# A change to a kernel

A Trainium2 kernel in Tile for eight cores. Each change is traced through the code before it is run; then its result is given, and at the end why.

## The reference

~~~python
import jax, jax.numpy as jnp
from jax import lax
import numpy as np
D_MODEL = 1024
BATCH = 1
SEQ = 2048
DEPTH = 1
POOL_WINDOWS = (2, 4, 8, 16)
POOL_GROUPS = len(POOL_WINDOWS)
POOL_GROUP_DIM = D_MODEL // 8
POOL_WIDTH = POOL_GROUPS * POOL_GROUP_DIM
HGRN_HEAD_DIM = 128
HGRN_HEADS = D_MODEL // HGRN_HEAD_DIM
HGRN_WIDTH = HGRN_HEADS * HGRN_HEAD_DIM
CHUNK = 64
NORM_EPS = 1e-6
IN_SIZES = (POOL_WIDTH, POOL_WIDTH, HGRN_WIDTH, HGRN_WIDTH, HGRN_WIDTH, HGRN_WIDTH, D_MODEL, D_MODEL)
IN_WIDTH = sum(IN_SIZES)
kernel_name = "hybrid_pool_hgrn2_gated_block"
def rms_norm(x, g):
    xf = x.astype(jnp.float32)
    y = xf * lax.rsqrt(jnp.mean(xf * xf, axis=-1, keepdims=True) + NORM_EPS)
    return (y * g.astype(jnp.float32)).astype(x.dtype)
def multiscale_pool(u):
    b, s, _ = u.shape
    uf = u.astype(jnp.float32)
    csum = lax.cumsum(uf, axis=1)
    pos = jnp.arange(s, dtype=jnp.float32) + 1.0
    outs = []
    for gi, w in enumerate(POOL_WINDOWS):
        sl = slice(gi * POOL_GROUP_DIM, (gi + 1) * POOL_GROUP_DIM)
        cg = csum[:, :, sl]
        prev = jnp.pad(cg, ((0, 0), (w, 0), (0, 0)))[:, :s]
        count = jnp.minimum(pos, float(w))[None, :, None]
        outs.append((cg - prev) / count - uf[:, :, sl])
    return jnp.stack(outs, axis=2)
def _hgrn2_chunk_step(state, inp):
    q, k, v, logf = inp
    cum = jnp.cumsum(logf, axis=2)
    o_inter = jnp.einsum('bhtk,bhkv->bhtv', q * jnp.exp(cum), state)
    c = q.shape[2]
    causal = jnp.tril(jnp.ones((c, c), dtype=bool))[:, :, None]
    diff = cum[:, :, :, None, :] - cum[:, :, None, :, :]
    decay = jnp.where(causal, jnp.exp(jnp.minimum(diff, 0.0)), 0.0)
    scores = jnp.sum(q[:, :, :, None, :] * k[:, :, None, :, :] * decay, axis=-1)
    o = o_inter + jnp.einsum('bhts,bhsv->bhtv', scores, v)
    last = cum[:, :, -1:, :]
    new_state = (jnp.exp(last[:, :, 0, :])[..., None] * state
                 + jnp.einsum('bhsk,bhsv->bhkv', k * jnp.exp(last - cum), v))
    return new_state, o
def hgrn2(q, k, v, logf):
    b, s, h, dk = q.shape
    n = s // CHUNK
    def to_chunks(t):
        return t.reshape(b, n, CHUNK, h, t.shape[-1]).transpose(1, 0, 3, 2, 4)
    state0 = jnp.zeros((b, h, dk, v.shape[-1]), jnp.float32)
    _, o = lax.scan(_hgrn2_chunk_step, state0,
                    (to_chunks(q), to_chunks(k), to_chunks(v), to_chunks(logf)))
    return o.transpose(1, 0, 3, 2, 4).reshape(b, s, h, v.shape[-1])
def setup_float32(seed: int = 0) -> dict:
    key = jax.random.key(0)
    ks = jax.random.split(key, 16)
    L, D = DEPTH, D_MODEL
    nrm = jax.random.normal
    return {
        "x": nrm(ks[0], (BATCH, SEQ, D), jnp.float32),
        "c": nrm(ks[1], (BATCH, D), jnp.float32),
        "w_ada": nrm(ks[2], (L, D, 3 * D), jnp.float32) * (0.5 * D ** -0.5),
        "b_ada": nrm(ks[3], (L, 3 * D), jnp.float32) * 0.02,
        "g_pre": 1.0 + 0.02 * nrm(ks[4], (L, D), jnp.float32),
        "g_post": 1.0 + 0.02 * nrm(ks[5], (L, D), jnp.float32),
        "w_in": nrm(ks[6], (L, D, IN_WIDTH), jnp.float32) * D ** -0.5,
        "pool_w": nrm(ks[7], (L, POOL_GROUPS, POOL_GROUP_DIM, POOL_GROUP_DIM), jnp.float32) * POOL_GROUP_DIM ** -0.5,
        "pool_scale": 1.0 + 0.02 * nrm(ks[8], (L, POOL_WIDTH), jnp.float32),
        "lb_logits": nrm(ks[9], (L, HGRN_WIDTH), jnp.float32),
        "hgrn_norm_g": 1.0 + 0.02 * nrm(ks[10], (L, HGRN_HEAD_DIM), jnp.float32),
        "w_pool_o": nrm(ks[11], (L, POOL_WIDTH, D), jnp.float32) * POOL_WIDTH ** -0.5,
        "w_hgrn_o": nrm(ks[12], (L, HGRN_WIDTH, D), jnp.float32) * HGRN_WIDTH ** -0.5,
        "w_out": nrm(ks[13], (L, D, D), jnp.float32) * D ** -0.5,
    }
def reference_float32(x, c, w_ada, b_ada, g_pre, g_post, w_in, pool_w, pool_scale, lb_logits,
              hgrn_norm_g, w_pool_o, w_hgrn_o, w_out):
    b, s, d = x.shape
    p = jax.nn.softmax(lb_logits.astype(jnp.float32), axis=0)
    lower_bounds = jnp.cumsum(p, axis=0) - p[0:1]
    split_idx = np.cumsum(IN_SIZES)[:-1].tolist()
    c_act = jax.nn.silu(c)
    for l in range(DEPTH):
        ada = c_act @ w_ada[l] + b_ada[l]
        shift, scale, gate = jnp.split(ada[:, None, :], 3, axis=-1)
        h = rms_norm(x, g_pre[l]) * (1.0 + scale) + shift
        (pv, pg, hq, hf, hi, hg, mg_pool, mg_hgrn) = jnp.split(h @ w_in[l], split_idx, axis=-1)
        pooled = multiscale_pool(pv)
        pooled = jnp.einsum('bsgc,gcd->bsgd', pooled, pool_w[l].astype(jnp.float32))
        pooled = pooled.reshape(b, s, POOL_WIDTH) * pool_scale[l]
        branch_a = (pooled.astype(x.dtype) * jax.nn.silu(pg)) @ w_pool_o[l]
        shp = (b, s, HGRN_HEADS, HGRN_HEAD_DIM)
        lb = jnp.clip(lower_bounds[l], 0.0, 1.0).reshape(HGRN_HEADS, HGRN_HEAD_DIM)
        zf = hf.astype(jnp.float32).reshape(shp)
        f = lb + (1.0 - lb) * jax.nn.sigmoid(zf)
        logf = jnp.log(jnp.maximum(f, 1e-30))
        k = 1.0 - f
        q = jax.nn.silu(hq.astype(jnp.float32)).reshape(shp)
        v = hi.astype(jnp.float32).reshape(shp)
        o = hgrn2(q, k, v, logf)
        o = rms_norm(o, hgrn_norm_g[l]).astype(x.dtype).reshape(b, s, HGRN_WIDTH)
        branch_b = (o * jax.nn.silu(hg)) @ w_hgrn_o[l]
        merged = jax.nn.sigmoid(mg_pool) * branch_a + jax.nn.sigmoid(mg_hgrn) * branch_b
        y = merged @ w_out[l]
        x = x + gate * rms_norm(y, g_post[l])
    return x
_drawn_inputs = setup_float32
def setup_float32(seed=0):
    import zlib
    import numpy as np
    out = dict(_drawn_inputs(seed))
    spreads = {}
    factors = {'g_pre': 6.838, 'g_post': 22.411, 'pool_scale': 26.62, 'hgrn_norm_g': 64.0}
    for name, (base, spread) in spreads.items():
        noise = np.random.default_rng([zlib.crc32(name.encode()), seed]).standard_normal(out[name].shape)
        drawn = base * np.exp(spread * noise) if base else spread * noise
        out[name] = __import__('jax').numpy.asarray(drawn.astype(out[name].dtype))
    for name, factor in factors.items():
        out[name] = (out[name] * factor).astype(out[name].dtype)
    return out
def setup_inputs():
    return {k: jnp.asarray(v).astype(jnp.bfloat16) for k, v in setup_float32(0).items()}
def reference(**inputs):
    out = reference_float32(**{k: v.astype(jnp.float32) for k, v in inputs.items()})
    return jax.tree.map(lambda v: v.astype(jnp.bfloat16), out)
~~~

## The kernel

This version passes the check below.

~~~python
import ml_dtypes
import numpy as np
import concourse.bass as bass
from concourse import mybir
from concourse.libnrt import PhysicalAddress, get_dma_mask_from_physical, logical_to_physical_core_id
BF = mybir.dt.bfloat16
F32 = mybir.dt.float32
U8 = mybir.dt.uint8
ACT = mybir.ActivationFunctionType
OP = mybir.AluOpType
NCORE = 8
D = 1024
KT = 8
P = 128
HALF = 1024
HALO = 16
EPS = 1e-6
WINDOWS = (2, 4, 8, 16)
MASKED = (1, 2, 4, 8)
def input_shard_spec():
    m = ("core_a", "core_b", "hbm")
    return {"w_ada": (None, m, None), "c": (None, m)}
def _level_masks():
    out = np.zeros((P, len(MASKED), 8, 64), np.uint8)
    s = np.arange(P)[:, None]
    r = np.arange(64)[None, :]
    for i, b in enumerate(MASKED):
        t = (r // b) * 2 * b + b + r % b
        m = (s // (2 * b) == t // (2 * b)) & (s % (2 * b) < b)
        out[:, i, :, :] = m[:, None, :]
    return out.reshape(P, -1)
def _same_token(m, dtype):
    i = np.arange(P)
    return (i[:, None] % m == i[None, :] % m).astype(dtype)
def _core_table():
    tab = np.zeros((NCORE, 4 * HALO + 2), np.float32)
    for r in range(NCORE):
        pos = r * P + np.arange(HALO) + 1.0
        for g, w in enumerate(WINDOWS):
            tab[r, g * HALO : (g + 1) * HALO] = 1.0 / np.minimum(pos, w)
        tab[r, 64] = 0.0 if r == 0 else 1.0
        tab[r, 65] = 1.0
    return tab
def kernel(tc, ins, outs):
    nc = tc.nc
    V, S, G, T = nc.vector, nc.scalar, nc.gpsimd, nc.tensor
    out = outs[0]
    ident_d = nc.inline_tensor(np.eye(P, dtype=np.float32).astype(ml_dtypes.bfloat16), name="ident_bf")
    mask_d = nc.inline_tensor(_level_masks(), name="lvl_masks")
    pair_d = nc.inline_tensor(_same_token(64, ml_dtypes.bfloat16), name="same_token")
    quad_d = nc.inline_tensor(_same_token(32, np.float32), name="same_token4")
    tab_d = nc.inline_tensor(_core_table(), name="core_tab")
    pid = nc.sync.partition_id()
    import contextlib
    with contextlib.ExitStack() as es:
        cst = es.enter_context(tc.sbuf_pool(name="cst", bufs=1))
        wp = es.enter_context(tc.sbuf_pool(name="wp", bufs=1))
        hp = es.enter_context(tc.sbuf_pool(name="hp", bufs=1))
        wk = es.enter_context(tc.sbuf_pool(name="wk", bufs=2))
        pmm = es.enter_context(tc.psum_pool(name="pmm", bufs=3))
        ptr = es.enter_context(tc.psum_pool(name="ptr", bufs=2))
        psc = es.enter_context(tc.psum_pool(name="psc", bufs=2))
        po = es.enter_context(tc.psum_pool(name="po", bufs=1))
        hand = {mybir.EngineType.PE, mybir.EngineType.SP, mybir.EngineType.Activation}
        start = contextlib.ExitStack()
        start.enter_context(tc.manual_schedule(engines=hand | {mybir.EngineType.Pool, mybir.EngineType.DVE}))
        x = ins["x"]
        w_in = ins["w_in"]
        xo = cst.tile([P, 2, D], BF, name="xo")
        xh = cst.tile([2 * HALO, D], BF, name="xh")
        crow = cst.tile([1, P], BF, name="crow")
        rows = cst.tile([48, P], BF, name="rows")
        ident = cst.tile([P, P], BF, name="ident")
        masks = cst.tile([P, 4, 512], U8, name="masks")
        tab = cst.tile([P, 66], F32, name="tab")
        mhalf = cst.tile([P, 8], F32, name="mhalf")
        epsb = cst.tile([P, 1], F32, name="epsb")
        pair = cst.tile([P, P], BF, name="pair")
        quad = cst.tile([P, P], F32, name="quad")
        gp4 = cst.tile([P, 256], BF, name="gp4")
        gp2 = cst.tile([P, 512], BF, name="gp2")
        wada = wp.tile([P, 3 * D], BF, name="wada", tag="w8", bufs=6)
        wh = wp.tile([P, KT, 4, P], BF, name="wh")
        wmg = [wp.tile([P, KT, 512], BF, name=f"wmg{i}", tag="w8", bufs=6) for i in range(4)]
        wpv = wp.tile([P, KT, 512], BF, name="wpv", tag="w8", bufs=6)
        wpg = wp.tile([P, KT, 512], BF, name="wpg", tag="w8", bufs=6)
        poolw = wp.tile([P, 4, P], BF, name="poolw")
        wpo = wp.tile([P, 4, D], BF, name="wpo", tag="w8", bufs=6)
        hall = [hp.tile([P, NCORE, KT, P], BF, name=f"hall{h}", tag="h16", bufs=2) for h in range(2)]
        dma = nc.sync.dma_start
        gdma = nc.gpsimd.dma_start
        def after(inst, on):
            tc.add_manual_dep(
                inst.ins,
                on.ins.name,
                mybir.DependencyInfo(mybir.DependencyClass.Sync, mybir.DependencyReason.DATA),
                reason="load order",
            )
            return inst
        def wcols(lo, n):
            return w_in[0, :, lo : lo + n].rearrange("(k p) n -> p k n", p=P)
        def load_wh(j, lo=0, hi=KT):
            src = w_in[0, lo * P : hi * P, bass.ds(pid * P + 1024 * (j + 1), P)]
            return dma(out=wh[:, lo:hi, j, :], in_=src.rearrange("(k p) n -> p k n", p=P))
        nc.scalar.dma_start(out=ident[:], in_=ident_d[:, :])
        dma(out=crow[:], in_=ins["c"][:, :])
        for i in range(2):
            dma(out=wada[:, i * D : (i + 1) * D], in_=ins["w_ada"][0, :, i * D : (i + 1) * D])
        dma(out=xo[:, 0, :], in_=x[0, bass.ds(pid * P, P), :])
        dma(out=xo[:, 1, :], in_=x[0, bass.ds(pid * P + HALF, P), :])
        dma(out=xh[0:HALO, :], in_=x[0, bass.ds((pid * P + 2 * HALF - HALO) % (2 * HALF), HALO), :])
        dma(out=xh[HALO:, :], in_=x[0, bass.ds(pid * P + HALF - HALO, HALO), :])
        load_wh(1, 0, 4)
        G.memset(mhalf[:], -0.5)
        G.memset(epsb[:], EPS)
        gdma(out=rows[0:8, :], in_=ins["g_pre"].rearrange("a (k p) -> (a k) p", p=P))
        gdma(out=rows[8:16, :], in_=ins["g_post"].rearrange("a (k p) -> (a k) p", p=P))
        gdma(out=rows[16:20, :], in_=ins["pool_scale"].rearrange("a (k p) -> (a k) p", p=P))
        gdma(out=rows[20:21, :], in_=ins["hgrn_norm_g"][:, :])
        gdma(out=rows[21:45, :], in_=ins["b_ada"].rearrange("a (k p) -> (a k) p", p=P))
        ada_own = [cst.tile([P, n], F32, name=f"ada_own{n}") for n in (16, 8)]
        adab = cst.tile([P, NCORE + 1, 16], F32, name="adab")
        adac = [adab[:, 0:NCORE, :], cst.tile([P, NCORE, 8], F32, name="adac8")[:]]
        hts2 = hp.tile([P, 2, KT, P], BF, name="hts2")
        hts = [hts2[:, h] for h in range(2)]
        hpl = hp.tile([P, KT, 2 * P + 2 * HALO], BF, name="hpl")
        hth = hpl[:, :, 2 * P :]
        og = [hp.tile([P, NCORE, P], BF, name=f"og{h}") for h in range(2)]
        ogr = [hp.tile([P, NCORE, P], BF, name=f"ogr{h}") for h in range(2)]
        ces = contextlib.ExitStack()
        coll = ces.enter_context(
            tc.collective(
                replica_groups=[list(range(NCORE))],
                shared_outs=[adac[0], adac[1], hall[0][:], hall[1][:], ogr[0][:], ogr[1][:]],
                sems=8,
            )
        )
        sem = coll.sems
        srcs = [xo[:, 0, :], xo[:, 1, :], xh[:]]
        ss = cst.tile([P, 4], F32, name="ss")
        rs = cst.tile([P, 3], F32, name="rs")
        xp = {}
        ON_ACT = (2, 3, 5, 7)
        def square(i):
            n = P if i < 2 else 2 * HALO
            sq = wk.tile([P, D], BF, name="sq", tag="tmp", bufs=4)
            if i == 0:
                S.activation(sq[:, 0:512], srcs[0][:, 0:512], ACT.Square, scale=1.0 / 32, accum_out=ss[:, 0:1])
                V.tensor_tensor_reduce(
                    sq[:, 512:], srcs[0][:, 512:], srcs[0][:, 512:], 1.0 / D, EPS, OP.mult, OP.add, accum_out=ss[:, 3:4]
                )
                return
            S.activation(sq[0:n, :], srcs[i], ACT.Square, scale=1.0 / 32, accum_out=ss[0:n, i : i + 1])
        def rstd(i):
            if i < 2:
                S.activation(rs[:, i : i + 1], ss[:, i : i + 1], ACT.Sqrt, bias=epsb[:] if i else ss[:, 3:4])
                return
            V.tensor_scalar_add(rs[:, i : i + 1], ss[:, i : i + 1], EPS)
            G.tensor_tensor(rs[:, i : i + 1], rs[:, i : i + 1], mhalf[:, 0:1], OP.pow)
        def normed(i):
            n = P if i < 2 else 2 * HALO
            xn = wk.tile([P, D], BF, name="xn", tag="tmp", bufs=4)
            pools = (ptr, ptr, pmm, pmm) if i == 0 else (psc, psc) if i == 1 else (ptr, ptr)
            tags = {id(ptr): "tr", id(pmm): "mm", id(psc): "sc"}
            ts = [pl.tile([P, 4, n], BF, name="xp", tag=tags[id(pl)]) for pl in pools]
            for a in range(2):
                V.tensor_scalar(xn[0:n, a * 512 : a * 512 + 512], srcs[i][0:n, a * 512 : a * 512 + 512], rs[0:n, i : i + 1], None, OP.mult)
                for k in ((0, 1, 2, 3), (4, 6, 5, 7))[a]:
                    on_act = k in ON_ACT
                    xp[i, k] = ts[on_act + (2 * a if i == 0 else 0)][:, 2 * a + (k % 2 if a == 0 else (k - 4) // 2), :]
                    T.transpose(xp[i, k], xn[0:n, k * P : (k + 1) * P], ident[0:n, 0:n])
        def modulate(i, ks):
            dst = hts[i] if i < 2 else hth
            for k in ks:
                src = xp[i, k]
                if k in ON_ACT:
                    S.activation(dst[:, k, :], src, ACT.Identity, bias=sh[:, k : k + 1], scale=am[:, k : k + 1])
                else:
                    V.tensor_scalar(dst[:, k, :], src, am[:, k : k + 1], sh[:, k : k + 1], OP.mult, OP.add)
        def spread(h, part, sg_):
            inc = coll.remote_dma_broadcast_einops(hall[h][:, :, part, :], hts[h][:, part, :], remote_sem=sg_, repeat="R p k f -> S p R k f")
            coll.wait_inc(sg_, inc, acquire=[hall[h][:, :, part, :]])
        wz = gp2
        G.memset(wz[:], 0.0)
        wt = po.tile([P, 512], F32, name="wt", tag="o")
        def spin(n, m=512):
            for _ in range(n):
                T.matmul(wt[:, 0:m], wz[:, 0:P], wz[:, 0:m], start=True, stop=True)
        V.memset(ss[:], 1.0)
        ccp = ptr.tile([P, 2], BF, name="ccp", tag="tr")
        T.transpose(ccp[:, 0:1], crow[:], ident[0:1, 0:1])
        ccol = cst.tile([P, 1], F32, name="ccol")
        V.tensor_copy(ccol[:], ccp[:, 0:1])
        csig = cst.tile([P, 1], F32, name="csig")
        S.activation(csig[:], ccol[:], ACT.Sigmoid)
        warmup = cst.tile([P, 2], BF, name="warmup")
        S.activation(warmup[:, 0:1], csig[:], ACT.Sqrt)
        cact = cst.tile([P, 1], BF, name="cact")
        V.tensor_mul(cact[:], ccol[:], csig[:])
        adap = psc.tile([P, 24], F32, name="adap", tag="sc")
        def ada_part(i, adap):
            lo, n = ((0, 16), (16, 8))[i]
            for j in range(lo, lo + n):
                T.matmul(adap[:, j : j + 1], wada[:, j * P : (j + 1) * P], cact[:], start=True, stop=True)
            return V.tensor_copy(ada_own[i][:], adap[:, lo : lo + n])
        def ada_share(i):
            inc = coll.remote_dma_broadcast_einops(adac[i], ada_own[i][:], remote_sem=sem[(0, 7)[i]], repeat="R p j -> S p R j")
            coll.wait_inc(sem[(0, 7)[i]], inc, acquire=[adac[i]])
        ada_done = ada_part(0, adap)
        spin(2)
        ada_share(0)
        square(0)
        rstd(0)
        square(1)
        rstd(1)
        for i in range(2):
            after(dma(out=wmg[0][:, :, i * 256 : (i + 1) * 256], in_=wcols(5120 + 256 * i, 256)), ada_done)
        load_wh(1, 4, 8)
        colp = pmm.tile([P, 48], BF, name="colp", tag="mm")
        T.transpose(colp[:, 0:45], rows[0:45, :], ident[0:45, 0:45])
        cols = cst.tile([P, 48], F32, name="cols")
        V.tensor_copy(cols[:, 0:45], colp[:, 0:45])
        V.tensor_copy(adab[:, 8, 0:8], colp[:, 21:29])
        V.tensor_scalar_add(adab[:, 8, 8:16], colp[:, 29:37], 1.0)
        spin(3)
        V.reciprocal(rs[:, 0:1], rs[:, 0:1])
        normed(0)
        adaf = cst.tile([P, 24], F32, name="adaf")
        V.tensor_reduce(adaf[:, 0:16], adab[:].rearrange("p r j -> p j r"), op=OP.add, axis=mybir.AxisListType.X)
        sh = adaf
        am = cst.tile([P, 8], F32, name="am")
        V.tensor_mul(am[:], adaf[:, 8:16], cols[:, 0:8])
        V.reciprocal(rs[:, 1:2], rs[:, 1:2])
        modulate(0, range(0, 4))
        spread(0, slice(0, 4), sem[1])
        modulate(0, range(4, 6))
        spread(0, slice(4, 6), sem[5])
        modulate(0, range(6, 8))
        spread(0, slice(6, 8), sem[6])
        S.activation(warmup[:, 1:2], am[:, 0:1], ACT.Sigmoid)
        mark = cst.tile([P, 1], BF, name="mark")
        begun = V.tensor_copy(mark[:], hts[0][:, 7, 0:1])
        after(load_wh(0), begun)
        load_wh(2)
        load_wh(3)
        dma(out=wada[:, 2 * D :], in_=ins["w_ada"][0, :, 2 * D :])
        gates = hp.tile([P, 16, 2, P], BF, name="gates")
        halves = {}
        READY = (0, 2, 1, 3, 4, 5, 6, 7)
        def gate_half(h, pair_):
            if pair_ == 0:
                halves[h] = [
                    pmm.tile([P, 2, P], F32, name="mg", tag="mm"),
                    (pmm if h else po).tile([P, 2, P], F32, name="mg", tag="mm" if h else "o"),
                ]
            for k in READY:
                for i in range(2):
                    m = 2 * pair_ + i
                    T.matmul(halves[h][i][:, pair_, :], wmg[0][:, k, m * P : (m + 1) * P], hts[h][:, k, :], start=k == 0, stop=k == KT - 1)
            if pair_ == 1:
                for i in range(2):
                    S.activation(gates[:, i:4:2, h, :], halves[h][i][:], ACT.Sigmoid)
        def gate_group(i, j):
            mg = pmm.tile([P, 2, 2, P], F32, name="mg", tag="mm")
            for m in range(2):
                for k in range(KT):
                    T.matmul(mg[:, m], wmg[i][:, k, (2 * j + m) * P : (2 * j + m + 1) * P], hts2[:, :, k, :], start=k == 0, stop=k == KT - 1)
            lo = 4 * i + 2 * j
            S.activation(gates[:, lo : lo + 2], mg[:], ACT.Sigmoid)
        gate_half(0, 0)
        normed(1)
        modulate(1, range(8))
        square(2)
        gate_half(0, 1)
        gate_half(1, 0)
        gate_half(1, 1)
        rstd(2)
        normed(2)
        modulate(2, range(8))
        dma(out=masks[:], in_=mask_d[:, :].rearrange("p (l n) -> p l n", l=4))
        dma(out=tab[:], in_=tab_d[bass.ds(pid, 1), :].partition_broadcast(P))
        hold = cst.tile([P, 1], BF, name="hold")
        for h in range(2):
            V.tensor_copy(hpl[:, :, h * P : (h + 1) * P], hts[h])
        held = G.tensor_copy(hold[:], hth[:, 0, 0:1])
        spread(1, slice(0, KT), sem[2])
        after(dma(out=wpv[:], in_=wcols(0, 512)), held)
        dma(out=wmg[1][:], in_=wcols(5632, 512))
        dma(out=poolw[:], in_=ins["pool_w"][0].rearrange("g c d -> c g d"))
        dma(out=wmg[2][:], in_=wcols(6144, 512))
        dma(out=wpg[:], in_=wcols(512, 512))
        dma(out=wmg[3][:], in_=wcols(6656, 512))
        dma(out=wpo[:], in_=ins["w_pool_o"][0].rearrange("(k p) n -> p k n", p=P))
        start.close()
        late = contextlib.ExitStack()
        late.enter_context(tc.manual_schedule(engines=hand))
        gpb = cst.tile([P, D], BF, name="gpb")
        class Head:
            pass
        CL = 2
        def chunks(tl, n):
            return tl[:, n * 512 : (n + 1) * 512].rearrange("p (g t c) -> p g c t", t=P, c=CL)
        def by_group(ps):
            return ps[:].rearrange("p (g c) t -> p g c t", c=CL)
        def chunk(tl, cc):
            return tl[:].rearrange("p (g t c) -> p g t c", t=P, c=CL)[:, cc // CL, :, cc % CL]
        def head_tiles(h):
            s = Head()
            s.h = h
            s.zf = {}
            s.q0 = wk.tile([P, HALF], BF, name="q0")
            s.qs = wk.tile([P, HALF], BF, name="qs")
            s.ks = wk.tile([P, HALF], BF, name="ks")
            s.ff = wk.tile([P, HALF], F32, name="ff")
            s.fb = wk.tile([P, HALF], BF, name="fb")
            s.vt = wk.tile([P, 8, P], BF, name="vt")
            s.sg = wk.tile([P, 8, P], BF, name="sg")
            return s
        def zf_part(s, n, ks):
            if ks[0] == 0:
                s.zf[n] = pmm.tile([P, 4, P], F32, name="zf", tag="mm")
            for k in ks:
                T.matmul(s.zf[n][:], wh[:, k, 1, :], hall[s.h][:, 4 * n : 4 * n + 4, k, :], start=k == 0, stop=k == KT - 1)
        def zf_group(s, n, ks=range(KT)):
            zf_part(s, n, ks)
            zf = s.zf[n]
            ms = slice(512 * n, 512 * n + 512)
            S.activation(chunks(s.ff, n), by_group(zf), ACT.Sigmoid)
            S.activation(chunks(s.ks, n), by_group(zf), ACT.Sigmoid, scale=-1.0)
            V.tensor_scalar_max(s.fb[:, ms], s.ff[:, ms], 1e-30)
            G.tensor_scalar_max(s.ff[:, ms], s.ff[:, ms], 1e-30)
            if n == 1:
                s.tf = [s.ff]
                s.tb = [s.fb]
                b = 2
                while b <= P:
                    tv = s.tf[-1][:].rearrange("p (n two c) -> p n two c", two=2, c=CL)
                    tn = wk.tile([P, HALF // b], F32, name=f"t{b}", bufs=1)
                    G.tensor_tensor(tn[:].rearrange("p (n c) -> p n c", c=CL), tv[:, :, 0, :], tv[:, :, 1, :], OP.mult)
                    s.tf.append(tn)
                    b *= 2
        def zq_group(s, n):
            zq = pmm.tile([P, 4, P], F32, name="zq", tag="mm")
            for k in range(KT):
                T.matmul(zq[:], wh[:, k, 0, :], hall[s.h][:, 4 * n : 4 * n + 4, k, :], start=k == 0, stop=k == KT - 1)
            sgq = wk.tile([P, 4, P], F32, name="sgq", tag="tmp", bufs=4)
            S.activation(sgq[:], zq[:], ACT.Sigmoid)
            V.tensor_mul(chunks(s.q0, n), by_group(zq), by_group(sgq))
            if n == 1:
                V.tensor_mul(s.qs[:], s.q0[:], s.fb[:])
        def zv_group(s, c2):
            zv = pmm.tile([P, 2, 256], F32, name="zv", tag="mm")
            for j in range(2):
                for k in range(KT):
                    T.matmul(zv[:, j, :], hall[s.h][:, 2 * c2 + j, k, :], wh[:, k, 2:4, :], start=k == 0, stop=k == KT - 1)
            S.copy(s.vt[:, 2 * c2 : 2 * c2 + 2, :], zv[:, :, 0:P])
            sgg = wk.tile([P, 2, P], F32, name="sgg")
            S.activation(sgg[:], zv[:, :, P:], ACT.Sigmoid)
            zg = wk.tile([P, 2, P], F32, name="zg")
            S.copy(zg[:], zv[:, :, P:])
            G.tensor_mul(s.sg[:, 2 * c2 : 2 * c2 + 2, :], zg[:], sgg[:])
        carry = [None]
        def attention(s):
            h = s.h
            sc = wk.tile([P, 8, P], BF, name="sc")
            scf = sc[:].rearrange("p c t -> p (c t)")
            for n in range(2):
                p0 = psc.tile([P, 4, P], F32, name="p0", tag="sc")
                for c in range(4):
                    T.matmul(p0[:, c, :], chunk(s.ks, 4 * n + c), chunk(s.q0, 4 * n + c), start=True, stop=True)
                V.tensor_mul(sc[:, 4 * n : 4 * n + 4, :], p0[:], ident[:].unsqueeze(1).to_broadcast([P, 4, P]))
            yield
            b = 1
            li = 0
            while b <= 64:
                m = P // (2 * b)
                mm = m * 8 // CL
                pl = psc.tile([P, 8, 64], F32, name="pl", tag="sc")
                for c in range(8):
                    qv = chunk(s.qs, c).rearrange("p (n two b) -> p n two b", two=2, b=b)[:, :, 1, :]
                    T.matmul(pl[:, c, :], chunk(s.ks, c), qv, start=True, stop=True)
                if b < 64:
                    tb = wk.tile([P, HALF // (2 * b)], BF, name=f"tb{2 * b}", bufs=1)
                    S.copy(tb[:], s.tf[li + 1][:])
                    s.tb.append(tb)
                tv = s.tb[li][:].rearrange("p (n two c) -> p n two c", two=2, c=CL)
                qv = s.qs[:].rearrange("p (n two b c) -> p n two b c", two=2, b=b, c=CL)[:, :, 1]
                kv = s.ks[:].rearrange("p (n two b c) -> p n two b c", two=2, b=b, c=CL)[:, :, 0]
                V.tensor_mul(qv, qv, tv[:, :, 0:1, :].to_broadcast([P, mm, b, CL]))
                V.tensor_mul(kv, kv, tv[:, :, 1:2, :].to_broadcast([P, mm, b, CL]))
                if b <= 8:
                    dst = scf.rearrange("p (n two b) -> p n two b", two=2, b=b)[:, :, 1, :]
                    plv = pl[:].rearrange("p c (n b) -> p (c n) b", b=b)
                    V.copy_predicated(dst, masks[:, li, :].rearrange("p (n b) -> p n b", b=b), plv)
                else:
                    for i in range(m):
                        lo = 2 * b * i
                        S.copy(sc[lo : lo + b, :, lo + b : lo + 2 * b], pl[lo : lo + b, :, b * i : b * i + b])
                b *= 2
                li += 1
                yield
            kp = ptr.tile([P, 8, P], BF, name="kp", tag="tr")
            for c in range(8):
                T.transpose(kp[:, c, :], chunk(s.ks, c), ident[:])
            kt = wk.tile([P, 8, P], BF, name="kt", bufs=1)
            S.copy(kt[:], kp[:])
            yield
            sb = wk.tile([P, 8, P], BF, name="sb", bufs=1)
            last = s.tf[-1]
            for n in range(2):
                ds = ptr.tile([P, 4, P], F32, name="ds", tag="tr")
                for c in range(4):
                    T.matmul(ds[:, c, :], kt[:, 4 * n + c, :], s.vt[:, 4 * n + c, :], start=True, stop=True)
                for c in range(4):
                    cc = 4 * n + c
                    if carry[0] is not None:
                        G.tensor_copy(sb[:, cc, :], carry[0][:])
                    sf = wk.tile([P, P], F32, name="sf", bufs=4)
                    if carry[0] is None:
                        V.tensor_copy(sf[:], ds[:, c, :])
                    else:
                        V.scalar_tensor_tensor(sf[:], carry[0][:], last[:, cc : cc + 1], ds[:, c, :], OP.mult, OP.add)
                    carry[0] = sf
            yield
            so = cst.tile([P, 8], F32, name=f"so{h}")
            yield
            for n in range(2):
                op = (po if n == 0 else ptr).tile([P, 4, P], F32, name="op", tag="o" if n == 0 else "tr")
                for c in range(4):
                    cc = 4 * n + c
                    inter = not (h == 0 and cc == 0)
                    T.matmul(op[:, c, :], sc[:, cc, :], s.vt[:, cc, :], start=True, stop=not inter)
                    if inter:
                        T.matmul(op[:, c, :], chunk(s.qs, cc), sb[:, cc, :], start=False, stop=True)
                osq = wk.tile([P, 4, P], BF, name="osq", tag="tmp", bufs=4)
                for c in range(4):
                    cc = 4 * n + c
                    S.activation(osq[:, c, :], op[:, c, :], ACT.Square, scale=P**-0.5, accum_out=so[:, cc : cc + 1])
                sn = slice(4 * n, 4 * n + 4)
                G.tensor_scalar_add(so[:, sn], so[:, sn], EPS)
                G.tensor_tensor(so[:, sn], so[:, sn], mhalf[:, 0:4], OP.pow)
                yield
                yield
                on = wk.tile([P, 4, P], F32, name="on", tag="tmp", bufs=4)
                for c in range(4):
                    S.activation(on[:, c, :], op[:, c, :], ACT.Copy, scale=so[:, 4 * n + c : 4 * n + c + 1])
                G.tensor_mul(og[h][:, sn, :], on[:], s.sg[:, sn, :])
            if h == 0:
                ada_share(1)
            inc = coll.remote_dma_broadcast_einops(ogr[h][:], og[h][:], remote_sem=sem[3 + h], rearrange="R p S v -> S p R v")
            coll.wait_inc(sem[3 + h], inc, acquire=[ogr[h][:]])
        pa = hp.tile([P, 4, 2 * P], BF, name="pa")
        seg = HALO + P
        pst = {}
        def pool_v(g):
            w = WINDOWS[g]
            pv = pmm.tile([P, 512], F32, name="pv", tag="mm")
            gs = slice(g * P, (g + 1) * P)
            for k in range(KT):
                T.matmul(pv[:, 0 : 2 * P + 2 * HALO], wpv[:, k, gs], hpl[:, k, :], start=k == 0, stop=k == KT - 1)
            u = wk.tile([P, 2, seg], F32, name="u")
            V.tensor_copy(u[:, :, HALO:], pv[:, 0:256].rearrange("p (h t) -> p h t", h=2))
            V.tensor_mul(
                u[:, :, 0:HALO],
                pv[:, 256 : 256 + 2 * HALO].rearrange("p (h t) -> p h t", h=2),
                tab[:, 64:66].unsqueeze(2).to_broadcast([P, 2, HALO]),
            )
            cur = u
            st = 1
            while st < w:
                nx = wk.tile([P, 2, seg], F32, name=f"ws{st}", tag="ws")
                lo = 2 * st - 1
                V.tensor_tensor(nx[:, :, lo:], cur[:, :, lo:], cur[:, :, lo - st : seg - st], OP.add)
                cur = nx
                st *= 2
            pl_ = wk.tile([P, 1, HALO], F32, name="pl_")
            V.tensor_tensor(pl_[:, 0, 0:HALO], cur[:, 0, HALO : 2 * HALO], tab[:, g * HALO : (g + 1) * HALO], OP.mult)
            pb = wk.tile([P, 2, P], BF, name="pb")
            V.scalar_tensor_tensor(pb[:], cur[:, :, HALO:], 1.0 / w, u[:, :, HALO:], OP.mult, OP.subtract)
            V.tensor_sub(pb[:, 0, 0:HALO], pl_[:, 0, 0:HALO], u[:, 0, HALO : 2 * HALO])
            pst[g] = pb
        def pool_g(g):
            gs = slice(g * P, (g + 1) * P)
            pg = pmm.tile([P, 2, P], F32, name="pg", tag="mm")
            for k in range(KT):
                T.matmul(pg[:], wpg[:, k, gs], hts2[:, :, k, :], start=k == 0, stop=k == KT - 1)
            sp = wk.tile([P, 2, P], F32, name="sp")
            S.activation(sp[:], pg[:], ACT.Sigmoid)
            V.tensor_mul(sp[:], sp[:], pg[:])
            pst[g] = (pst[g], sp)
        def pool_p(g):
            pb, sp = pst[g]
            pp = ptr.tile([P, 2, P], F32, name="pp", tag="tr")
            T.matmul(pp[:], poolw[:, g, :], pb[:], start=True, stop=True)
            V.scalar_tensor_tensor(pa[:, g, :], pp[:].rearrange("p h t -> p (h t)"), cols[:, 16 + g : 17 + g], sp[:].rearrange("p h t -> p (h t)"), OP.mult, OP.mult)
        ma = hp.tile([P, 8, 2, P], BF, name="ma")
        def branch_a(j):
            ba = pmm.tile([P, 4, P], F32, name="ba", tag="mm")
            for m in range(4):
                for g in range(4):
                    T.matmul(ba[:, m, :], wpo[:, g, (4 * j + m) * P : (4 * j + m + 1) * P], pa[:, g, 0:P], start=g == 0, stop=g == 3)
            V.tensor_mul(ma[:, 4 * j : 4 * j + 4, 0, :], ba[:], gates[:, 4 * j : 4 * j + 4, 0, :])
        bas = {}
        def branch_a2(i):
            for n in range(2):
                bas[i, n] = (pmm if i else ptr).tile([P, 4, 64], F32, name="ba2", tag="mm" if i else "tr")
                for m in range(4):
                    for g in range(4):
                        T.matmul(
                            bas[i, n][:, m, :],
                            wpo[:, g, (4 * n + m) * P : (4 * n + m + 1) * P],
                            pa[:, g, P + 64 * i : P + 64 * i + 64],
                            start=g == 0,
                            stop=g == 3,
                        )
        def gated(i, n):
            ts = slice(64 * i, 64 * i + 64)
            cs = slice(4 * n, 4 * n + 4)
            V.tensor_mul(ma[:, cs, 1, ts], bas[i, n][:], gates[:, cs, 1, ts])
        mbs, ots, yps = {}, {}, {}
        def o_in(h):
            gp_ = ptr.tile([P, 8, P], BF, name="gp_", tag="tr")
            for k in range(KT):
                T.transpose(gp_[:, k, :], ogr[h][:, k, :], ident[:])
            ots[h] = wk.tile([P, 8, P], BF, name="ot", tag="omt", bufs=2)
            S.activation(ots[h][:], gp_[:], ACT.Copy, scale=cols[:, 20:21])
            mbs[h] = wk.tile([P, 8, P], BF, name="mb", tag="q0")
        gens = []
        def tick():
            for g in list(reversed(gens)):
                try:
                    next(g)
                except StopIteration:
                    gens.remove(g)
        s0 = head_tiles(0)
        for ks in (range(0, 4), range(4, 6)):
            for n in range(2):
                zf_part(s0, n, ks)
        for n in range(2):
            zf_group(s0, n, range(6, 8))
        for n in range(2):
            zq_group(s0, n)
        zv_group(s0, 0)
        gens.append(attention(s0))
        tick()
        for c2 in range(1, 4):
            zv_group(s0, c2)
            tick()
        s1 = head_tiles(1)
        for n in range(2):
            zf_group(s1, n)
            tick()
            zq_group(s1, n)
            tick()
        zv_group(s1, 0)
        gens.append(attention(s1))
        tick()
        for c2 in range(1, 4):
            zv_group(s1, c2)
            tick()
        ada_part(1, psc.tile([P, 24], F32, name="adap", tag="sc"))
        who = hp.tile([P, KT, D], BF, name="who", tag="h16", bufs=2)
        wout = hp.tile([P, KT, D], BF, name="wout", tag="h16", bufs=2)
        dma(out=who[:], in_=ins["w_hgrn_o"][0].rearrange("(k p) n -> p k n", p=P))
        dma(out=wout[:], in_=ins["w_out"][0].rearrange("(k p) n -> p k n", p=P))
        dma(out=pair[:], in_=pair_d[:, :])
        dma(out=quad[:], in_=quad_d[:, :])
        def gate_rows():
            gp = cst.tile([P, 8], BF, name="gp")
            V.tensor_reduce(adaf[:, 16:24], adac[1].rearrange("p r j -> p j r"), op=OP.add, axis=mybir.AxisListType.X)
            V.tensor_add(adaf[:, 16:24], adaf[:, 16:24], cols[:, 37:45])
            V.tensor_mul(gp[:], adaf[:, 16:24], cols[:, 8:16])
            return gp
        def gate_vector(gp):
            gpp = pmm.tile([8, P], F32, name="gpp", tag="mm")
            T.matmul(gpp[:], gp[:], ident[:], start=True, stop=True)
            gpr = cst.tile([8, P], BF, name="gpr")
            V.tensor_copy(gpr[:], gpp[:])
            gpd = nc.dram_tensor("gate_row", [1, D], BF)
            dma(out=gpd[:, :].rearrange("a (k p) -> (a k) p", p=P), in_=gpr[:])
            dma(out=gpb[:], in_=gpd[:, :].partition_broadcast(P))
            for n in range(2):
                dma(out=gp2[64 * n : 64 * n + 64, :], in_=gpd[:, 512 * n : 512 * n + 512].partition_broadcast(64))
            for e in range(4):
                dma(out=gp4[32 * e : 32 * e + 32, :], in_=gpd[:, colq[e] : colq[e] + 256].partition_broadcast(32))
        colq = [512 * (e % 2) + 256 * (e // 2) for e in range(4)]
        for step in "V0 m10 G0 V1 m11 P0 G1 V2 m20 P1 G2 V3 m21 P2 G3 m30 O0 P3 m31".split():
            a = int(step[1])
            if step == "G3":
                gpr = gate_rows()
            if step == "P3":
                gate_vector(gpr)
            if step[0] == "V":
                pool_v(a)
            elif step[0] == "G":
                pool_g(a)
            elif step[0] == "P":
                pool_p(a)
                continue
            elif step[0] == "O":
                o_in(a)
                continue
            else:
                gate_group(a, int(step[2]))
            tick()
        while gens:
            tick()
        late.close()
        es.enter_context(tc.manual_schedule(engines=hand | {mybir.EngineType.DVE}))
        colq = [512 * (e % 2) + 256 * (e // 2) for e in range(4)]
        S.activation(hold[:], gates[:, 15, 1, 0:1], ACT.Sqrt)
        for j in range(2):
            branch_a(j)
        ces.close()
        outb = [
            wk.tile([P, D], BF, name="outb0", tag="qs"),
            wk.tile([P, 512], BF, name="outb1", tag="ks"),
            wk.tile([P, 256], BF, name="outb2", tag="fb"),
            wk.tile([P, 256], BF, name="outb3", tag="vt"),
        ]
        recv = [[wp.tile([P, 4, D], BF, name=f"recv{h}{j}", tag="w8", bufs=6) for j in range(2)] for h in range(2)]
        x2 = wk.tile([P, 512], BF, name="x2", tag="sg")
        x4 = wk.tile([P, 2, 256], BF, name="x4", tag="kt", bufs=1)
        for e in range(2):
            dma(out=x2[64 * e : 64 * e + 64, :], in_=x[0, bass.ds(pid * P + HALF, 64), 512 * e : 512 * e + 512])
        for g in range(2):
            for e in range(4):
                dma(
                    out=x4[32 * e : 32 * e + 32, g, :],
                    in_=x[0, bass.ds(pid * P + HALF + 64 + 32 * g, 32), colq[e] : colq[e] + 256],
                )
        recvq = wp.tile([P, 2, 4, 512], BF, name="recvq", tag="w8", bufs=6)
        landings = [recv[h][j][:] for h in range(2) for j in range(2)] + [recvq[:]]
        for h in range(2):
            for j in range(2):
                dma(out=recv[h][j][:, 0, 0:64], in_=x[0, 0:P, 0:64])
        dma(out=recvq[:, 0, 0, 0:64], in_=x[0, 0:P, 0:64])
        gat = es.enter_context(tc.collective(replica_groups=[list(range(NCORE))], shared_outs=landings, sems=12))
        def landing(g, j):
            if g < 2:
                return recv[g][j][0 : (P, 64)[g]]
            return recvq[64 * (g - 2) : 64 * (g - 1), j]
        def source(g, n):
            return outb[0][:, pieces[0][n]] if g == 0 else outb[g][64 * n : 64 * n + 64, :]
        def sem_of(g, n, j):
            return gat.sems[4 * g + 2 * n + j if g < 2 else 4 + 2 * g + j]
        expect = {}
        pieces = [(slice(0, 512), slice(512, 1024))] * 2 + [(slice(0, 256), slice(256, 512))] * 2
        def send(*groups):
            for arm in tc.SwitchCoreId([mybir.EngineType.Pool], n=128):
                rank = arm.logical % NCORE
                base = arm.logical - rank
                phys = [logical_to_physical_core_id(base + r, arm.node_id_4) for r in range(NCORE)]
                dst = PhysicalAddress.from_phys(phys[0], node_id=arm.node_id_4)
                incs = [bin(get_dma_mask_from_physical(p, phys[0])).count("1") for p in phys]
                j = rank // 4
                for g in groups:
                    if rank > 0 or g > 1:
                        for n, sl in enumerate(pieces[g]):
                            gat.remote_dma(
                                landing(g, j)[:, rank % 4, sl],
                                source(g, n),
                                remote_sem=sem_of(g, n, j),
                                pid=dst.pnc,
                                routing_id=dst.rid,
                                dma_engine_mask=get_dma_mask_from_physical(phys[rank], phys[0]),
                            )
                    if rank == 0:
                        if g == 0:
                            gat.wait_entry_barrier(synchronizes=landings)
                        if g < 2:
                            expect[g] = (sum(incs[1:4]), sum(incs[4:8]))
                        else:
                            expect[g] = (2 * sum(incs[0:4]), 2 * sum(incs[4:8]))
        def collect(g):
            whole = [slice(0, 512)]
            for n, sl in enumerate(pieces[g] if g < 2 else whole):
                for j in range(2):
                    for arm in tc.SwitchCoreId([mybir.EngineType.Pool], n=128):
                        if arm.logical % NCORE == 0:
                            gat.wait_inc(sem_of(g, n, j), expect[g][j], acquire=[landing(g, j)[:, :, sl]])
            rows_ = out[0, HALF * (g > 0) : HALF * (g > 0) + HALF, :].rearrange("(r p) d -> p r d", p=P)
            if g < 2:
                rows_ = rows_[0 : (P, 64)[g]]
                with tc.If(pid == 0):
                    for n, sl in enumerate(pieces[g]):
                        if g == 0 or n == 0:
                            for i in range(n, n + 1 + g):
                                dma(out=rows_[:, 0, pieces[g][i]], in_=source(g, i))
                        for j in range(2):
                            lo = 1 - j
                            dma(out=rows_[:, 4 * j + lo : 4 * j + 4, sl], in_=landing(g, j)[:, lo:, sl])
                return
        def store4():
            rows_ = out[0, HALF:, :].rearrange("(r p) d -> p r d", p=P)
            with tc.If(pid == 0):
                for g in (2, 3):
                    for j in range(2):
                        for e in range(2):
                            dma(
                                out=rows_[32 * g : 32 * g + 32, 4 * j : 4 * j + 4, 512 * e : 512 * e + 512],
                                in_=landing(g, j)[32 * e : 32 * e + 32],
                            )
        def branch_b(h, n):
            bb = pmm.tile([P, 4, P], F32, name="bb", tag="mm")
            for i in range(4):
                for k in range(KT):
                    T.matmul(bb[:, i, :], who[:, k, (4 * n + i) * P : (4 * n + i + 1) * P], ots[h][:, k, :], start=k == 0, stop=k == KT - 1)
            tm = wk.tile([P, 4, P], BF, name="tm", tag="tmp", bufs=4)
            V.tensor_mul(tm[:], bb[:], gates[:, 8 + 4 * n : 12 + 4 * n, h, :])
            V.tensor_add(mbs[h][:, 4 * n : 4 * n + 4, :], tm[:], ma[:, 4 * n : 4 * n + 4, h, :])
        banks = ((0, 512), (512, 256), (768, 256))
        def project(h, n, ks):
            lo, w = banks[n]
            if ks[0] == 0:
                yps[h, n] = (psc if n < 2 else pmm).tile([P, w], F32, name="yp", tag="sc" if n < 2 else "mm")
            for k in ks:
                T.matmul(yps[h, n][:], mbs[h][:, k, :], wout[:, k, lo : lo + w], start=k == 0, stop=k == KT - 1)
        subs = ((0, 320), (320, 192))
        def project2(n, ks):
            lo, w = subs[n]
            first = (1, n) not in yps
            if first:
                yps[1, n] = psc.tile([P, w], F32, name="yq", tag="sc")
            for k in ks:
                for e in range(2):
                    T.matmul(
                        yps[1, n][64 * e : 64 * e + 64, :],
                        mbs[1][:, k, 0:64],
                        wout[:, k, 512 * e + lo : 512 * e + lo + w],
                        start=first and k == ks[0],
                        stop=not first and k == ks[-1],
                    )
        def project4(g, ks):
            first = g not in yps
            if first:
                yps[g] = pmm.tile([P, 256], F32, name="yf", tag="mm")
            for k in ks:
                for e in range(4):
                    T.matmul(
                        yps[g][32 * e : 32 * e + 32, :],
                        mbs[1][:, k, 32 * g : 32 * g + 32],
                        wout[:, k, colq[e] : colq[e] + 256],
                        start=k == 0,
                        stop=k == KT - 1,
                    )
        bbs = {}
        def merge(g, ms):
            bbs[g, ms[0]] = pmm.tile([P, 4, 64], F32, name="bh", tag="mm")
            for m in ms:
                for k in range(KT):
                    T.matmul(
                        bbs[g, ms[0]][:, m - ms[0], :],
                        who[:, k, m * P : m * P + P],
                        ots[1][:, k, 64 * g : 64 * g + 64],
                        start=k == 0,
                        stop=k == KT - 1,
                    )
        def join(g, ms):
            lo, n = ms[0], len(ms)
            ts = slice(64 * g, 64 * g + 64)
            tm = wk.tile([P, 4, 64], BF, name="tm", tag="tmp", bufs=4)
            V.tensor_mul(tm[:, 0:n], bbs[g, lo][:, 0:n], gates[:, 8 + lo : 8 + lo + n, 1, ts])
            V.tensor_add(mbs[1][:, lo : lo + n, ts], tm[:, 0:n], ma[:, lo : lo + n, 1, ts])
        def inverse(ysum):
            yr = wk.tile([P, 1], F32, name="yri", bufs=4)
            S.activation(yr[:], ysum[:], ACT.Sqrt, bias=epsb[:])
            V.reciprocal(yr[:], yr[:])
            return yr
        def square2(yss, yt, n):
            lo, w = subs[n]
            ysq = wk.tile([P, 512], BF, name="ysq", tag="tmp", bufs=4)
            S.activation(ysq[:, 0:w], yps[1, n][:], ACT.Square, scale=1.0 / 32, accum_out=yss[:, n : n + 1])
            V.tensor_mul(yt[:, lo : lo + w], yps[1, n][:], gp2[:, lo : lo + w])
        yss4, yts4 = {}, {}
        def square4(g):
            yss4[g] = wk.tile([P, 1], F32, name="yss4")
            yts4[g] = wk.tile([P, 256], F32, name="yt4", tag="ff")
            ysq = wk.tile([P, 512], BF, name="ysq", tag="tmp", bufs=4)
            S.activation(ysq[:, 0:256], yps[g][:], ACT.Square, scale=1.0 / 32, accum_out=yss4[g][:])
            V.tensor_mul(yts4[g][:], yps[g][:], gp4[:])
        lo4, hi4 = range(0, 4), range(4, 8)
        def finish():
            ys = wk.tile([P, 3], F32, name="ys")
            yr = wk.tile([P, 1], F32, name="yr")
            yt = wk.tile([P, D], F32, name="yt", tag="ff")
            for n, (lo, w) in enumerate(banks):
                yp = yps[0, n]
                ysq = wk.tile([P, 512], BF, name="ysq", tag="tmp", bufs=4)
                S.activation(ysq[:, 0:w], yp[:], ACT.Square, scale=1.0 / 32, accum_out=ys[:, n : n + 1])
                if n == 1:
                    V.tensor_scalar(yr[:], ys[:, 0:1], ys[:, 1:2], EPS, OP.add, OP.add)
                elif n == 2:
                    S.activation(yr[:], ys[:, 2:3], ACT.Sqrt, bias=yr[:])
                V.tensor_mul(yt[:, lo : lo + w], yp[:], gpb[:, lo : lo + w])
            V.reciprocal(yr[:], yr[:])
            for n, sl in enumerate(pieces[0]):
                V.scalar_tensor_tensor(outb[0][:, sl], yt[:, sl], yr[:], xo[:, 0, sl], OP.mult, OP.add)
                if n == 0:
                    for i, ms in enumerate((lo4, hi4)):
                        gated(0, i)
                        join(0, ms)
            send(0)
            collect(0)
        branch_b(0, 0)
        branch_b(0, 1)
        o_in(1)
        for ks in (lo4, hi4):
            for n in range(3):
                project(0, n, ks)
        branch_a2(0)
        merge(0, lo4)
        merge(0, hi4)
        finish()
        for ks in (lo4, hi4):
            for n in range(2):
                project2(n, ks)
        yss2 = wk.tile([P, 2], F32, name="yss2")
        yhl = wk.tile([P, 4], BF, name="yhl")
        yt2 = wk.tile([P, 512], F32, name="yt2", tag="ff")
        square2(yss2, yt2, 0)
        square2(yss2, yt2, 1)
        G.tensor_copy(yhl[:, 0:2], yss2[:])
        G.tensor_sub(yhl[:, 2:4], yss2[:], yhl[:, 0:2])
        branch_a2(1)
        for n in range(2):
            gated(1, n)
        ysum = ptr.tile([P, 1], F32, name="ysum", tag="tr")
        for n in range(4):
            T.matmul(ysum[:], pair[:], yhl[:, n : n + 1], start=n == 0, stop=n == 3)
        yr2 = inverse(ysum)
        V.scalar_tensor_tensor(outb[1][:], yt2[:], yr2[:], x2[:], OP.mult, OP.add)
        parts = (lo4, range(4, 6), range(6, 8))
        for ms in parts:
            merge(1, ms)
        for ms in parts:
            join(1, ms)
        for ks in parts:
            project4(2, ks)
        sums = {}
        def total4(g):
            sums[g] = ptr.tile([P, 1], F32, name="ysum", tag="tr")
            T.matmul(sums[g][:], quad[:], yss4[g][:], start=True, stop=True)
        def out4(g):
            yr4 = inverse(sums[g])
            V.scalar_tensor_tensor(outb[g][:], yts4[g][:], yr4[:], x4[:, g - 2, :], OP.mult, OP.add)
        square4(2)
        project4(3, range(0, 6))
        total4(2)
        project4(3, range(6, 8))
        out4(2)
        square4(3)
        total4(3)
        out4(3)
        send(1, 2, 3)
        for g in (1, 2, 3):
            collect(g)
        store4()
~~~

## The check

Each version is built for the chip and then run in the instruction-level simulator with its race detector on. The run must end, and the outputs must be finite and agree with the reference within bounds. A version can fail by a data race, a semaphore race, a deadlock, NaN or inf, wrong values, a read of memory that it has not written, or a refusal by the build. The simulator fills memory that was never written with NaN and refuses most reads of bytes that still belong to an earlier tile. Tile gives a tile its slot at its first write; tiles of one tag take their slots in the order in which the code first writes them, while other ready work may be reordered; a deadlock over slots is found when the kernel is built.

## Change 1, to the kernel above

~~~diff
--- before.py
+++ after.py
@@ -150,13 +150,15 @@
                     sq[:, 512:], srcs[0][:, 512:], srcs[0][:, 512:], 1.0 / D, EPS, OP.mult, OP.add, accum_out=ss[:, 3:4]
                 )
                 return
+            if i == 2:
+                V.tensor_tensor_reduce(sq[0:n, :], srcs[i], srcs[i], 1.0 / D, EPS, OP.mult, OP.add, accum_out=ss[0:n, 2:3])
+                return
             S.activation(sq[0:n, :], srcs[i], ACT.Square, scale=1.0 / 32, accum_out=ss[0:n, i : i + 1])
         def rstd(i):
             if i < 2:
                 S.activation(rs[:, i : i + 1], ss[:, i : i + 1], ACT.Sqrt, bias=epsb[:] if i else ss[:, 3:4])
                 return
-            V.tensor_scalar_add(rs[:, i : i + 1], ss[:, i : i + 1], EPS)
-            G.tensor_tensor(rs[:, i : i + 1], rs[:, i : i + 1], mhalf[:, 0:1], OP.pow)
+            G.tensor_tensor(rs[:, i : i + 1], ss[:, i : i + 1], mhalf[:, 0:1], OP.pow)
         def normed(i):
             n = P if i < 2 else 2 * HALO
             xn = wk.tile([P, D], BF, name="xn", tag="tmp", bufs=4)
@@ -209,6 +211,7 @@
         ada_done = ada_part(0, adap)
         spin(2)
         ada_share(0)
+        G.tensor_tensor(rs[:, 2:3], epsb[:], mhalf[:, 0:1], OP.pow)
         square(0)
         rstd(0)
         square(1)
~~~

### Trace

1. The hunks in order.
 - `square(i)`: for i == 2 the ScalarE Square with accumulator is replaced by `V.tensor_tensor_reduce` over `sq[0:32, :]`, both inputs `srcs[2]` = `xh[:]` ([32, 1024] BF), scale 1/D, initial EPS, accumulator `ss[0:32, 2:3]`.
 - `rstd(2)`: the VectorE add of EPS goes; the Pool pow now reads `ss[:, 2:3]` directly, exponent `mhalf[:, 0:1]`, and writes `rs[:, 2:3]`.
 - After `ada_share(0)`: a new Pool pow, `epsb` to the power -0.5, into `rs[:, 2:3]`. Tags touched: `tmp` (same allocation of `sq`); no PSUM, no semaphores by hand.

2. Arithmetic of the reduce. The i == 0 form uses `1.0 / D, EPS, OP.mult, OP.add` over half a row and yields sum/D + EPS in `ss[:, 3:4]`, which `rstd(0)` then uses as the bias for the other half's mean. So the reduction's initial value EPS enters once. For i == 2 the same arguments over 1024 columns give mean + EPS. The removed `tensor_scalar_add(..., EPS)` is thus covered: (mean + EPS)^-0.5 is formed. Is EPS added per element instead? That would give 1024·1e-6 = 0.001 against a mean near 1, about 0.05 percent in rstd, small either way.

3. Operand legality. Both inputs of the new reduce are `xh[:]`, SBUF, starting at partition 0, same quadrant, so the Trainium skill's VectorE clause on inputs starting in different quadrants does not apply. Output `sq` is BF in SBUF, 32 partitions, and the accumulator is F32 [32, 1]; the i == 0 call has the same dtypes with 128 partitions. The shapes are `sq[0:n, :]` [32, 1024], `srcs[2]` [32, 1024]: equal.

4. Who writes `ss[32:128, 2]`? The pow reads all 128 partitions of `ss[:, 2:3]`. `V.memset(ss[:], 1.0)` runs before `square(0)` in program order, on VectorE; partitions 32..127 hold 1.0, and 1.0^-0.5 = 1.0 is finite. Partitions 0..31 are overwritten by the reduce. `normed(2)` reads `rs[0:n, 2:3]` with n = 32 only. Closed by the memset.

5. The order reduce to pow: VectorE writes `ss[0:32, 2:3]`, Pool reads it. Is a wait produced? Inside `manual_schedule(engines=...)` the engines' order is by hand, but dependencies by tile access still get semaphores from Tile; the original pow likewise consumed a VectorE result through `rs`. The pow reads `ss`, a tile whose accesses are recorded. Closed.

6. The new early pow. Inputs `epsb[:]` [128, 1] and `mhalf[:, 0:1]` [128, 1], both F32 SBUF, written by `G.memset(epsb[:], EPS)` and `G.memset(mhalf[:], -0.5)` earlier on Pool. Each core works its own 16 partitions in both, so the Trainium skill's warning on Q7 cores reading another core's partitions does not arise. Result (1e-6)^-0.5 = 1000, finite. It is discarded: the later pow writes `rs[:, 2:3]` again, same engine, same partitions, before `normed(2)` reads it. Its purpose is plausibly to take any first-use cost of pow early.

7. Does the early write to `rs` conflict? `rstd(0)` writes `rs[:, 0:1]` on ScalarE, then `V.reciprocal(rs[:, 0:1])`; `rstd(1)` column 1. Column 2 is disjoint bytes. `rs` is a `cst` tile, bufs=1, with its own name; its first write moves from ScalarE's Sqrt to this Pool pow. With a name of its own it displaces no other tile of a tag. Closed by `rs = cst.tile([P, 3], F32, name="rs")`.

8. Pool order around the early pow: it follows `ada_share(0)`, whose `coll.wait_inc` may hold a queue. Does the pow block behind it, or any peer depend on it? If the wait sits on Pool, the pow comes after the send, and nothing the send needs depends on `rs`; the next Pool work is `spread(0, ...)`, which needs `hts`, produced from `rs[:, 0:1]` by ScalarE and VectorE. ScalarE's Sqrt writes a different column, so even a coarse tile-level order makes it follow the pow, not precede it. No cycle.

9. VectorE queue order. `square(2)` is called after `modulate(1, range(8))` and before `gate_half(0, 1)`. VectorE's reduce waits on `xh` loads, issued at the start on the sync queue, and on a `tmp` slot. Allocations of tag `tmp`: sq0, sq1, xn0, xn1, then sq2 takes sq0's slot (bufs=4), whose users, the Square on ScalarE and the reduce on VectorE, are long done; xn2 takes sq1's. First writes: sq2 on VectorE precedes xn2 on VectorE. Closed, no cycle.

10. ScalarE loses one Square and its accumulator read; its wait on `xh` goes too. The remaining `modulate(2, ...)` reads `xp`, `am`, `sh`, untouched. `xh` is then read only by VectorE, in queue order.

11. Weighing: every operand is written before its read, values agree. The riskiest new access is the 128-partition read of `ss[:, 2:3]`, closed by `V.memset(ss[:], 1.0)`. The forecast is a pass, with small residual doubt on the builder's handling of the early overwritten pow.

Verdict before the run: it passes the check (chance of passing: 90 in 100).

### Result

The version passed the check.

## Why change 1 passed

A near version produced NaN or inf:

~~~text
concourse.bass_interp.WorkerFailure: Worker process crashed during simulation: 1 (exit code 1), 2 (exit code 1), 3 (exit code 1), 4 (exit code 1), 5 (exit code 1), 6 (exit code 1), 7 (exit code 1), 8 (exit code 1)
Worker 1 raised bass_rust.NonfiniteError: so0_918 has 128 nonfinite elements, 100%
(The other workers' errors are in this exception's `raised`, and on stderr.)
~~~

From that version to this one:

~~~diff
--- before.py
+++ after.py
@@ -212,5 +212,5 @@
         spin(2)
         ada_share(0)
-        G.tensor_tensor(mhalf[:, 1:2], epsb[:], mhalf[:, 0:1], OP.pow)
+        G.tensor_tensor(rs[:, 2:3], epsb[:], mhalf[:, 0:1], OP.pow)
         square(0)
         rstd(0)
~~~

The scratch result of the early pow is 1e-6 to the power -0.5, about 1000, and it has to land where nothing later reads it. The line that keeps this right is `G.tensor_tensor(rs[:, 2:3], epsb[:], mhalf[:, 0:1], OP.pow)`. Column 2 of `rs` is rewritten over all 128 partitions by the pow in `rstd(2)`, on the same engine, before `normed(2)` reads it.

The near version wrote the 1000 into `mhalf[:, 1:2]`. Column 1 is not spare: attention computes `G.tensor_tensor(so[:, sn], so[:, sn], mhalf[:, 0:4], OP.pow)`, so columns 1 and 5 of `so0` would be raised to about 1000 instead of -0.5. In fp32 any base above roughly 1.093 then overflows. The message fits: `so0_918 has 128 nonfinite elements, 100%`. One column of 128 partitions, likely column 1 read as `scale=so[:, 4 * n + c : 4 * n + c + 1]`, though the message names no instruction. The deciding rule comes from the code: the constant tile has a second, wider reader.

The other risk, 128 partitions of `ss[:, 2:3]` read when the reduction writes 32, is closed by `V.memset(ss[:], 1.0)`.

On a chip. No chip run of this version is shown, and a pass in the simulator leaves that open.

The trace in hindsight. The forecast was right. Step 6 decided it: the early value about 1000 in `rs[:, 2:3]` is overwritten "before `normed(2)` reads it". Step 4 closed the partitions outside the 32 rows.

Step 5 rests on a guess that dependencies are still synchronised inside `manual_schedule`, and step 8 leaves open whether `coll.wait_inc` holds a queue. By default that call only declares a coming count; it executes nothing and holds no engine, so that doubt was empty. The pass settles, for the simulator, the doubt about the early overwritten pow. Step 2's alternative, EPS added per element, is not settled, since step 2 itself puts that at about 0.05 percent.

To carry over. When a throwaway instruction is added, list every later reader of the columns it writes, wider slices such as `mhalf[:, 0:4]` included, and check that each sees a rewrite first.
